# A change to a kernel

A Trainium2 kernel in Tile for eight cores. Each change is traced through the code before it is run; then its result is given, and at the end why.

## The inputs

From the reference program:

~~~python
D_MODEL = 1024
BATCH = 1
SEQ = 512
DEPTH = 1
D_PLE = 256
EPS = 1e-6
GLA_HEADS = 4
GLA_DK = 64
GLA_DV = 128
GLA_LOWRANK = 16
GLA_TAU = 16.0
GLA_CHUNK = 64
GLA_QK = GLA_HEADS * GLA_DK
GLA_V = GLA_HEADS * GLA_DV
CONV_WIDTH = D_MODEL // 2
CONV_K = 3
D_MIX = GLA_V + CONV_WIDTH
IN_SPLIT_SIZES = (GLA_QK, GLA_QK, GLA_V, GLA_V, GLA_LOWRANK, CONV_WIDTH, CONV_WIDTH, CONV_WIDTH)
D_IN = sum(IN_SPLIT_SIZES)
IN_SPLIT_POINTS = tuple(int(c) for c in np.cumsum(IN_SPLIT_SIZES)[:-1])
N_GROUPS = 4
EXPERTS_PER_GROUP = 4
N_EXPERTS = N_GROUPS * EXPERTS_PER_GROUP
TOP_K = 2
D_EXPERT = D_MODEL // 2
kernel_name = "hymba_gla_shortconv_hiermoe_ple"
_drawn_inputs = setup_float32
def setup_float32(seed: int = 0) -> dict:
    key = jax.random.key(0)
    ks = jax.random.split(key, 24)
    f32 = jnp.float32
    def nrm(k, shape, scale):
        return jax.random.normal(k, shape, f32) * scale
    def gain(k, shape):
        return 1.0 + 0.02 * jax.random.normal(k, shape, f32)
    L = DEPTH
    return {
        "x": nrm(ks[0], (BATCH, SEQ, D_MODEL), 1.0),
        "p": nrm(ks[1], (DEPTH, BATCH, SEQ, D_PLE), 1.0),
        "g_mix": gain(ks[2], (L, D_MODEL)),
        "w_in": nrm(ks[3], (L, D_MODEL, D_IN), D_MODEL ** -0.5),
        "w_gla_gate": nrm(ks[4], (L, GLA_LOWRANK, GLA_QK), GLA_LOWRANK ** -0.5),
        "b_gla_gate": nrm(ks[5], (L, GLA_QK), 0.1),
        "g_gla_out": gain(ks[6], (L, GLA_DV)),
        "w_conv": nrm(ks[7], (L, CONV_K, CONV_WIDTH), CONV_K ** -0.5),
        "w_out": nrm(ks[8], (L, D_MIX, D_MODEL), D_MIX ** -0.5),
        "g_moe": gain(ks[9], (L, D_MODEL)),
        "w_group": nrm(ks[10], (L, D_MODEL, N_GROUPS), D_MODEL ** -0.5),
        "b_group": nrm(ks[11], (L, N_GROUPS), 0.01),
        "w_router": nrm(ks[12], (L, D_MODEL, N_EXPERTS), D_MODEL ** -0.5),
        "b_router": nrm(ks[13], (L, N_EXPERTS), 0.01),
        "w_exp_gate": nrm(ks[14], (L, N_EXPERTS, D_MODEL, D_EXPERT), D_MODEL ** -0.5),
        "w_exp_up": nrm(ks[15], (L, N_EXPERTS, D_MODEL, D_EXPERT), D_MODEL ** -0.5),
        "w_exp_down": nrm(ks[16], (L, N_EXPERTS, D_EXPERT, D_MODEL), D_EXPERT ** -0.5),
        "g_ple": gain(ks[17], (L, D_MODEL)),
        "w_ple_gate": nrm(ks[18], (L, D_MODEL, D_MODEL), D_MODEL ** -0.5),
        "w_ple_proj": nrm(ks[19], (L, D_PLE, D_MODEL), D_PLE ** -0.5),
        "g_final": gain(ks[20], (D_MODEL,)),
    }
def setup_float32(seed=0):
    import zlib
    import numpy as np
    out = dict(_drawn_inputs(seed))
    spreads = {}
    factors = {'b_gla_gate': 2.73,
     'g_gla_out': 5.081,
     'g_moe': 3.58,
     'b_group': 4.377,
     'b_router': 8.0,
     'g_ple': 8.0,
     'g_final': 2.952}
    for name, (base, spread) in spreads.items():
        noise = np.random.default_rng([zlib.crc32(name.encode()), seed]).standard_normal(out[name].shape)
        drawn = base * np.exp(spread * noise) if base else spread * noise
        out[name] = __import__('jax').numpy.asarray(drawn.astype(out[name].dtype))
    for name, factor in factors.items():
        out[name] = (out[name] * factor).astype(out[name].dtype)
    return out
def setup_inputs():
    return {k: jnp.asarray(v).astype(jnp.bfloat16) for k, v in setup_float32(0).items()}
~~~

## The kernel

This version passes the check below. Parts that the changes do not touch are left out, as marked.

~~~python
import math
from concourse import bass, mybir
from concourse.libnrt import PhysicalAddress, get_dma_mask_from_physical, logical_to_physical_core_id
F32 = mybir.dt.float32
BF16 = mybir.dt.bfloat16
I32 = mybir.dt.int32
ALU = mybir.AluOpType
ACT = mybir.ActivationFunctionType
AX = mybir.AxisListType
GROUPS = [list(range(8))]
EPS = 1e-6
CAP = 96
GSCALE = 2.0 ** 80
def input_shard_spec():
    eight = ("core_a", "core_b", "hbm")
    return {
        "w_exp_gate": (None, eight, None, None),
        "w_exp_up": (None, eight, None, None),
        "w_exp_down": (None, eight, None, None),
    }
def kernel(tc, ins, outs):
    nc = tc.nc
    V, S, G, T, SP = nc.vector, nc.scalar, nc.gpsimd, nc.tensor, nc.sync
    out = outs[0][0]
    with tc.sbuf_pool(name="sb", bufs=1) as sb, tc.sbuf_pool(name="wk", bufs=2) as wk, \
# ... lines 26 to 29 left out
        def tile(shape, dt, name):
            return sb.tile(shape, dt, name=name, tag=shared.get(name, name))
        def mmt(dt=F32, cols=512):
            return pm.tile([128, cols], dt, name="mm", tag="mm")
        def mst(dt=F32, cols=512):
            return psm.tile([128, cols], dt, name="ms", tag="ms")
        def after(ins_, before, why="order"):
            tc.add_manual_dep(ins_.ins, before.ins.name, NOSYNC, reason=why)
        def trt(dt=BF16, cols=1024):
            return pt.tile([128, cols], dt, name="tr", tag="tr")
        NOSYNC = mybir.DependencyInfo(mybir.DependencyClass.NoSync, mybir.DependencyReason.DATA)
# ... lines 41 to 46 left out
        scrap = pw.tile([128, 512], F32, name="scrap")
        def warm(n, after=None):
            for _ in range(n):
                w = T.matmul(scrap[:], lhsT=ones[:], rhs=hot[:], start=True, stop=True)
                if after is not None:
                    tc.add_manual_dep(w.ins, after.ins.name, NOSYNC, reason="in the wait behind this one")
            return w
# ... lines 54 to 65 left out
        S.dma_start(out=rows[0:8, :], in_=ins["g_mix"][0].rearrange("(k p) -> k p", p=128))
        S.dma_start(out=rows[8:16, :], in_=ins["g_moe"][0].rearrange("(k p) -> k p", p=128))
        S.dma_start(out=rows[16:24, :], in_=ins["g_ple"][0].rearrange("(k p) -> k p", p=128))
# ... lines 69 to 96 left out
        gated = {}
        def load(event, dst, src):
            gated.setdefault(event, []).append(SP.dma_start(out=dst, in_=src))
        def fire(event, ins_):
            for d in gated.pop(event, ()):
                tc.add_manual_dep(d.ins, ins_.ins.name,
                                  mybir.DependencyInfo(mybir.DependencyClass.Sync, mybir.DependencyReason.DATA),
                                  reason="keep the DMA queues free for the exchange")
# ... lines 105 to 146 left out
        G.affine_select(out=idb[:], in_=ones[:], pattern=[[-1, 128]], compare_op=ALU.is_equal,
                        fill=0.0, base=0, channel_multiplier=1)
# ... lines 149 to 157 left out
        G.affine_select(out=causal[:], in_=ones[:], pattern=[[1, 128]], compare_op=ALU.is_ge,
                        fill=0.0, base=0, channel_multiplier=-1)
# ... lines 160 to 168 left out
        G.affine_select(out=strict[:], in_=ones[:], pattern=[[1, 128]], compare_op=ALU.is_gt,
                        fill=0.0, base=0, channel_multiplier=-1)
# ... lines 171 to 176 left out
        G.memset(eps_d[:], EPS)
        def rsqrt(dst, src, eps):
            V.tensor_scalar(dst, src, eps, None, ALU.add)
            G.tensor_tensor(dst, dst, mhalf[:, 0:dst.shape[1]], ALU.pow)
        def rsqrt_act(dst, src, eps, scale=1.0):
            S.activation(dst, src, ACT.Ln, bias=eps[:], scale=scale)
            return S.activation(dst, dst, ACT.Exp, scale=-0.5)
        cps = mst(BF16, 1024)
        one = T.transpose(cps[:, 0:24], rows[:], idb[0:24, 0:24])
# ... lines 186 to 189 left out
        gmix, gmoe, gple = cols[:, 0:8], cols[:, 8:16], cols[:, 16:24]
# ... lines 191 to 193 left out
        sq0 = wk.tile([128, 1024], BF16, name="sq")
        S.activation(sq0[:], xt[:, 0], ACT.Square, accum_out=rt[:, 0:1])
        sq1 = wk.tile([128, 1024], BF16, name="sq")
        one = V.scalar_tensor_tensor(sq1[:], xt[:, 1], 1.0, xt[:, 1], ALU.mult, ALU.mult, accum_out=rt[:, 1:2])
# ... lines 198 to 219 left out
        one = V.tensor_copy(xhf[:], tph[:, 0:16].rearrange("p (t k) -> p t k", t=2))
# ... lines 221 to 235 left out
        rB = tile([128, 258], F32, "rB")
        S.copy(rB[:, 2:258], prb[:, 0:256])
        pwg = mst()
        T.matmul(pwg[:, 0:128], lhsT=spread[:].rearrange("a c k -> a (c k)"),
                 rhs=wgate[:].unsqueeze(1).broadcast_to([16, 2, 64]), start=True, stop=True)
        wgf = tile([128, 128], F32, "wgf")
        V.tensor_copy(wgf[:], pwg[:, 0:128])
        tpr = mst(BF16, 1024)
        T.transpose(tpr[:, 0:5], rows2[:], idb[0:5, 0:5])
        V.tensor_copy(cols[:, 24:29], tpr[:, 0:5])
        V.tensor_scalar(gout[:], cols[:, 28:29], math.sqrt(128.0), None, ALU.mult)
        pa, pkq = mmt(), mmt()
        pc = [mmt(), mmt()]
        def step(t, i, kk, parts):
            first, last = t == 0 and i == 0, t == 1 and i == 7
            if "a" in parts:
                g = kk // 2
                T.matmul(pa[g * 32:(g + 1) * 32, 0:256], lhsT=wa[:, kk], rhs=hx[t][:, kk, 2:258],
                         start=(t == 0 and kk % 2 == 0), stop=(t == 1 and kk % 2 == 1), tile_position=(0, g * 32))
            if "k" in parts:
                T.matmul(pkq[:, 0:256], lhsT=wkq[:, kk], rhs=hx[t][:, kk, 2:258], start=first, stop=last)
            for n, part in enumerate("cu"):
                if part in parts:
                    T.matmul(pc[n][:, 0:258], lhsT=wcub[:, n, kk], rhs=hx[t][:, kk, 0:258], start=first, stop=last)
        for i in range(4):
            step(0, i, order[i], "k")
        for i in range(4, 8):
            step(0, i, order[i], "k")
            for c in (2 * i - 8, 2 * i - 7):
                step(0, c, order[c], "c")
        for i, kk in enumerate(order):
            step(0, i, kk, "u")
        for t in range(2):
            for i, kk in enumerate(order):
                step(t, i, kk, "a")
        for i, kk in enumerate(order):
            step(1, i, kk, "k")
        aT = tile([128, 256], F32, "aT")
        V.tensor_tensor(aT[:], pa[:, 0:256], rB[:, 2:258], ALU.mult)
        pz = trt(F32, 512)
        T.matmul(pz[:, 0:256], lhsT=wgf[:], rhs=aT[:], start=True, stop=True)
        for i, kk in enumerate(order):
            step(1, i, kk, "cu")
        prh = mst()
        T.matmul(prh[:, 0:16], lhsT=onesq[:], rhs=xhq[:].rearrange("p t k -> p (t k)"), start=True, stop=True)
        rh2 = tile([128, 2], F32, "rh2")
        V.tensor_reduce(out=rh2[:], in_=prh[:, 0:16].rearrange("p (t k) -> p t k", t=2), axis=AX.X, op=ALU.add)
        rsqrt(rh2[:], rh2[:], 1024 * EPS)
        V.tensor_scalar(rB[:, 0:2], rh2[:], 32.0, hm[:], ALU.mult, ALU.mult)
        kq = tile([128, 4, 64], F32, "kq")
        V.tensor_tensor(kq[:].rearrange("p n t -> p (n t)"), pkq[:, 0:256], rB[:, 2:258], ALU.mult)
        pb = mmt()
        n = 0
        for t in range(2):
            for k in range(8):
                T.matmul(pb[:, 0:256], lhsT=wcub[:, 2, k], rhs=hx[t][:, k, 2:258], start=(n == 0), stop=(n == 15))
                n += 1
        pc.append(pb)
        urgent = tc.high_priority()
        urgent.__enter__()
# ... lines 296 to 299 left out
        mn = tile([128, 256], F32, "mn")
        V.tensor_scalar(mn[:], pz[:, 0:256], bz, 0.0, ALU.add, ALU.min)
        cum = tile([128, 256], F32, "cum")
        V.tensor_tensor_scan(cum[:], mn[:], az[:], 0.0, ALU.add, ALU.subtract)
        cum4 = cum[:].rearrange("p (n t) -> p n t", n=4)
        ref = cum4[:, :, 31:32]
# ... lines 306 to 325 left out
        V.tensor_tensor(kcl[:], kcf[:], ex[:, 8:10].unsqueeze(2).broadcast_to([64, 2, 128]), ALU.mult)
        urgent.__exit__(None, None, None)
        V.tensor_scalar(ex[:, 4:8], ex[:, 4:8], hm[0:64, :], None, ALU.mult)
        qs = tile([64, 4, 64], F32, "qs")
        G.tensor_tensor(qs[:], qt[:], ex[:, 4:8].unsqueeze(2).broadcast_to([64, 4, 64]), ALU.mult)
# ... lines 331 to 335 left out
        with tc.collective(replica_groups=GROUPS, shared_outs=[every[:], ryc[:], ryg[:]], sems=3) as cc:
# ... lines 337 to 343 left out
            S.activation(cv[:], ue[:, 0:256], ACT.Copy, scale=wcv[:, 0:1])
            V.scalar_tensor_tensor(cv[:], ue[:, 1:257], wcv[:, 1:2], cv[:], ALU.mult, ALU.add)
            V.scalar_tensor_tensor(cv[:], ue[:, 2:258], wcv[:, 2:3], cv[:], ALU.mult, ALU.add)
            G.tensor_tensor(cv[:], cv[:], rB[:, 2:258], ALU.mult)
            V.tensor_tensor(cv[:], cv[:], pc[2][:, 0:256], ALU.mult)
            yc = tile([128, 2, 256], BF16, "yc")
            S.copy(yc[:, 0], cv[:])
            V.tensor_tensor(yc[:, 1], cv[:], yc[:, 0], ALU.subtract)
            inc = cc.remote_dma_broadcast_einops(
# ... lines 353 to 359 left out
            for m in range(2):
                q = mmt()
                n = 0
                for t in range(2):
# ... lines 364 to 368 left out
                if m == 0:
# ... lines 370 to 374 left out
                    kc = tile([128, 3, 64], F32, "kc")
                    S.copy(kc[:], tkv)
                    ps = trt(F32, 512)
                    psv = ps[:, 0:256].rearrange("p (m t) -> p m t", m=2)
                    for i in range(2):
                        T.matmul(psv[0:64, i, 0:64], lhsT=kt[:, 2 * i], rhs=qt[:, 2 * i], start=True, stop=True)
                        T.matmul(psv[0:64, i, 64:128], lhsT=kce[:, i], rhs=qt[:, 2 * i + 1], start=True, stop=True)
                        T.matmul(psv[64:128, i, 64:128], lhsT=kt[:, 2 * i + 1], rhs=qt[:, 2 * i + 1],
                                 start=True, stop=True)
                    V.tensor_tensor(sT[0:64], psv[0:64], causal[0:64].unsqueeze(1).broadcast_to([64, 2, 128]), ALU.mult)
                    V.tensor_tensor(sT[64:128, :, 64:128], psv[64:128, :, 64:128],
                                    causal[64:128, 64:128].unsqueeze(1).broadcast_to([64, 2, 64]), ALU.mult)
                    pu0 = mst()
                    T.matmul(pu0[0:64, 0:128], lhsT=kc[:, 2], rhs=v[:, 0], start=True, stop=True)
                    u0 = tile([64, 128], F32, "u0")
                    S.copy(u0[:], pu0[0:64, 0:128])
            pu = mst()
            for m in range(2):
# ... lines 393 to 398 left out
            cc.wait_inc(cc.sems[0], inc, acquire=[every[:]])
            po = [mmt() for m in range(2)]
            for m in range(2):
                one = T.matmul(po[m][:, 0:128], lhsT=sT[:, m], rhs=v[:, m], start=True, stop=False)
                after(one, pu_last)
            one = T.matmul(po[1][:, 0:128], lhsT=q2[:].rearrange("p n t -> p (n t)"), rhs=u0[:], start=False, stop=False)
            px = [mmt() for c in range(2)]
            C2 = [slice(0, 256), slice(256, 512)]
            def outproj(ry, steps, behind=None):
                rya = ry[:].rearrange("p (a b) c i -> p a b c i", b=2)
                for n in steps:
                    g, l, a = (1, 0)[n // 8], n // 4 % 2, n % 4
                    for h in range(2):
                        for b in range(2):
                            o = h * 64 + b * 32
                            for c in range(2):
                                one = T.matmul(px[c][o:o + 32, 0:256], lhsT=rya[:, a, b, l, :], tile_position=(0, o),
                                               rhs=wout[:, g * 4 + a, h * 512 + c * 256:h * 512 + (c + 1) * 256],
                                               start=(n == 0), stop=(n == 15))
                                if behind is not None:
                                    after(one, behind)
                return one
            outproj(ryc, range(0, 3))
            tpp = mst(BF16, 1024)
# ... lines 423 to 432 left out
            V.tensor_tensor(gs[:], gs[:], gg, ALU.mult)
            rs = every[:, bass.ds(peer_t, 1), :].rearrange("p a f -> p (a f)")
            ro = tile([128, 2], F32, "ro")
            sqo = tile([128, 2, 128], BF16, "sqo")
            yb = tile([128, 2, 128], F32, "yb")
            for m in range(2):
                po_last = T.matmul(po[m][:, 0:128], lhsT=qs[:, 2 * m:2 * m + 2].rearrange("p n t -> p (n t)"), rhs=rs,
                         start=False, stop=True)
                S.activation(sqo[:, m], po[m][:, 0:128], ACT.Square, accum_out=ro[:, m:m + 1])
                V.tensor_tensor(yb[:, m], po[m][:, 0:128], gs[:, m], ALU.mult)
            outproj(ryc, range(3, 8), po_last)
            rsqrt_act(ro[:], ro[:], eps_o)
            ty = [trt(F32, 512) for m in range(2)]
            yg = tile([128, 2, 256], BF16, "yg")
            for m in range(2):
                V.tensor_scalar(yb[:, m], yb[:, m], ro[:, m:m + 1], None, ALU.mult)
                ty_last = T.transpose(ty[m][:, 0:128], yb[:, m], idf[:])
            for c in range(2):
                ty_last = T.matmul(px[c][:, 0:256], lhsT=idb[:], rhs=xown[:, C2[c]], start=False, stop=False)
            warm(7, ty_last)
            for m in range(2):
                ms = slice(m * 128, (m + 1) * 128)
                if m == 0:
                    S.activation(yg[:, 0, ms], ty[m][:, 0:128], ACT.Copy, scale=gout[:])
                else:
                    V.tensor_scalar(yg[:, 0, ms], ty[m][:, 0:128], gout[:], None, ALU.mult)
            for m in range(2):
                ms = slice(m * 128, (m + 1) * 128)
                got = V.scalar_tensor_tensor(yg[:, 1, ms], ty[m][:, 0:128], gout[:], yg[:, 0, ms], ALU.mult, ALU.subtract)
            fire("y", got)
# ... lines 463 to 466 left out
        pair = tile([128, 128], F32, "pair")
        one = G.tensor_tensor(pair[:, 0:64], idf[:, 0:64], idf[:, 64:128], ALU.add)
        G.tensor_copy(pair[:, 64:128], pair[:, 0:64])
        fold = tile([128, 4, 64], BF16, "fold")
        G.memset(fold[:], 0.0)
        fold16 = tile([128, 16], F32, "fold16")
        one = V.tensor_reduce(out=fold16[:], in_=idf[:].rearrange("p (r i) -> p i r", i=16), axis=AX.X, op=ALU.add)
        after(one, got)
        for j in range(4):
            G.tensor_copy(fold[:, j, j * 16:(j + 1) * 16], fold16[:])
# ... lines 477 to 479 left out
        brf = tile([64, 20], F32, "brf")
        V.tensor_tensor(wrf[:], wrt[:], gmoe.unsqueeze(2).broadcast_to([128, 8, 20]), ALU.mult)
        V.tensor_scalar(wrf[:, :, 0:4], wrf[:, :, 0:4], GSCALE, None, ALU.mult)
        V.tensor_scalar(brf[:, 0:4], brt[:, 0:4], GSCALE, None, ALU.mult)
        V.tensor_copy(brf[:, 4:20], brt[:, 4:20])
        x1T = tile([128, 4, 128], F32, "x1T")
        ss1 = tile([128, 2], F32, "ss1")
        S.copy(x1[:, C2[0]], px[0][:, 0:256])
        got_x1 = V.tensor_copy(x1[:, C2[1]], px[1][:, 0:256])
        sq = wk.tile([128, 1024], BF16, name="sq")
        sq_a = S.activation(sq[:, 0:256], px[0][:, 0:256], ACT.Square, accum_out=ss1[:, 0:1])
        sq = wk.tile([128, 1024], BF16, name="sq")
        sq_v = V.scalar_tensor_tensor(sq[:, 0:256], px[1][:, 0:256], 1.0, x1[:, C2[1]], ALU.mult, ALU.mult,
                                      accum_out=ss1[:, 1:2])
        after(sq_v, got_x1)
        pr1 = mst()
        for c in range(2):
            px1 = trt(F32, 512)
            for i in range(2):
                got_tr = T.transpose(px1[:, i * 128:(i + 1) * 128], x1[:, c * 256 + i * 128:c * 256 + (i + 1) * 128], idf[:])
            px1v = px1[:, 0:256].rearrange("p (c n) -> p c n", c=2)
            if c == 0:
                after(S.copy(x1T[:, 0:2], px1v), sq_a)
            else:
                got_x1T = V.tensor_copy(x1T[:, 2:4], px1v)
                after(got_x1T, sq_v)
        for c in range(2):
            got_pr1 = T.matmul(pr1[:, 0:1], lhsT=pair[:], rhs=ss1[:, c:c + 1], start=(c == 0), stop=(c == 1))
            after(got_pr1, got_tr)
        r1 = tile([128, 1], F32, "r1")
        rsqrt_act(r1[:], pr1[:, 0:1], eps_d, 1.0 / 1024)
        hs = tile([128, 512], BF16, "hs")
        S.activation(hs[:, C2[0]], x1[:, C2[0]], ACT.Copy, scale=r1[:])
        after(V.tensor_scalar(hs[:, C2[1]], x1[:, C2[1]], r1[:], None, ALU.mult), got_x1T)
        hall = tile([128, 4, 1024], BF16, "hall")
        routed = []
        def route():
            plg = mmt()
            for n, c in enumerate(range(4)):
                for h in range(2):
                    last = T.matmul(plg[0:64, 0:20], lhsT=x1T[:, c, h * 64:(h + 1) * 64], rhs=wrf[:, h * 4 + c],
                             start=(h == 0 and n == 0), stop=(h == 1 and n == 3))
                    if n == 0:
                        after(last, got_pr1)
            routed.append(warm(4, last))
            lg = tile([64, 20], F32, "lg")
            V.scalar_tensor_tensor(lg[:], plg[0:64, 0:20], r1[0:64, :], brf[:], ALU.mult, ALU.add)
            gm = tile([64, 1], F32, "gm")
            V.tensor_reduce(out=gm[:], in_=lg[:, 0:4], axis=AX.X, op=ALU.max)
            ml = tile([64, 16], F32, "ml")
            V.scalar_tensor_tensor(ml[:].rearrange("p (g e) -> p g e", e=4),
                                   lg[:, 0:4].unsqueeze(2).broadcast_to([64, 4, 4]), gm[:],
                                   lg[:, 4:20].rearrange("p (g e) -> p g e", e=4), ALU.subtract, ALU.add)
            top = tile([64, 8], F32, "top")
            V.max(top[:], ml[:])
            gd = tile([64, 20], F32, "gd")
            V.tensor_scalar(gd[:, 0:4], lg[:, 0:4], gm[:], 1.0 / GSCALE, ALU.subtract, ALU.mult)
            V.tensor_scalar(gd[:, 4:20], ml[:], top[:, 0:1], None, ALU.subtract)
            ge = tile([64, 20], F32, "ge")
            last_exp = S.activation(ge[:], gd[:], ACT.Exp)
            gsum = tile([64, 2], F32, "gsum")
            V.tensor_reduce(out=gsum[:, 0:1], in_=ge[:, 0:4], axis=AX.X, op=ALU.add)
            comb = tile([64, 16], F32, "comb")
            V.scalar_tensor_tensor(comb[:], ml[:], top[:, 1:2], ge[:, 4:20], ALU.is_ge, ALU.mult, accum_out=gsum[:, 1:2])
# ... lines 544 to 546 left out
            tc.add_manual_dep(pre.ins, last_exp.ins.name,
                              mybir.DependencyInfo(mybir.DependencyClass.NoSync, mybir.DependencyReason.DATA),
                              reason="after the last exponential of the routing")
            return comb
        cmb = tile([128, 4, 2], F32, "cmb")
        with tc.collective(replica_groups=GROUPS, shared_outs=[hall[:], cmb[:]], sems=3) as cc:
            def send_h(h):
                cols = slice(h * 512, (h + 1) * 512)
                inc = cc.remote_dma_broadcast_einops(
                    hall[:, :, cols], hs[h * 64:(h + 1) * 64, :], remote_sem=cc.sems[h],
                    repeat="R (j i) d -> S (R i) j d", sizes={"j": 4, "i": 16})
                cc.wait_inc(cc.sems[h], inc, acquire=[hall[:, :, cols]])
# ... lines 559 to 566 left out
        for c in range(2):
            for h in range(2):
                one = T.matmul(px2[c][h * 64:(h + 1) * 64, 0:256], lhsT=idf[:, h * 64:(h + 1) * 64], rhs=x1[:, C2[c]],
                               start=True, stop=False)
                after(one, routed[0])
        def warm2(bank, n, behind, size=512):
            for _ in range(n):
                after(T.matmul(bank[:, 0:size], lhsT=ones[:], rhs=hot[:, 0:size], start=True, stop=True), behind)
        scrap1 = mmt()
        warm2(scrap1, 20, one, 96)
        selz = tile([128, 14], BF16, "selz")
        G.memset(selz[:, 0:6], 0.0)
        sel = selz[:, 6:14]
        cmbf = cmb[:].rearrange("p j e -> p (j e)")
        V.tensor_scalar(sel, cmbf, 0.0, None, ALU.is_gt)
        ppos = trt(F32, 512)
        T.matmul(ppos[:, 0:8], lhsT=strict[:], rhs=sel, start=True, stop=False)
        for j in range(1, 4):
            T.matmul(ppos[:, 0:8], lhsT=ones[:], rhs=selz[:, 6 - 2 * j:14 - 2 * j], start=False, stop=(j == 3))
        pcnt = ppos[:, 8:10]
        for j in range(4):
            got_pcnt = T.matmul(pcnt, lhsT=ones[:], rhs=sel[:, 2 * j:2 * j + 2], start=(j == 0), stop=(j == 3))
        warm2(scrap1, 10, got_pcnt, 96)
        off = tile([128, 8], F32, "off")
        V.tensor_scalar(off[:], cmbf, 0.0, 4096.0, ALU.is_le, ALU.mult)
        pos = tile([128, 8], F32, "pos")
        posb = tile([128, 8], BF16, "posb")
        V.tensor_tensor(posb[:], ppos[:, 0:8], off[:], ALU.add)
        V.tensor_tensor(pos[:], ppos[:, 0:8], off[:], ALU.add)
        most = tile([16, 1], F32, "most")
        got_most = V.tensor_reduce(out=most[:], in_=pcnt[0:16, :], axis=AX.X, op=ALU.max)
        ob = tile([128, 4, 1024], BF16, "ob")
        def fold_gain(kk, behind):
            one = V.tensor_scalar(wpg[:, kk], wpg[:, kk], gple[:, kk:kk + 1], None, ALU.mult)
            after(one, behind)
        def select(where, where_b):
            P = tile([128, 4, 2, CAP], BF16, "P")
            Pw = tile([128, 4, 256], BF16, "Pw")
            for j in range(4):
                got_P = V.tensor_tensor(P[:, j], iota[:, 0:CAP].unsqueeze(1).broadcast_to([128, 2, CAP]),
                                        where_b[:, 2 * j:2 * j + 2].unsqueeze(2).broadcast_to([128, 2, CAP]), ALU.is_equal)
            if where is pos:
                after(got_most, got_P)
            for j in range(4):
                for e in range(2):
                    G.tensor_scalar(Pw[:, j, e * CAP:(e + 1) * CAP], iota[:, 0:CAP], where[:, 2 * j + e:2 * j + e + 1],
                                    cmb[:, j, e:e + 1], ALU.is_equal, ALU.mult)
            G.tensor_copy(Pw[:, :, 192:256], Pw[:, :, 128:192])
            xg = tile([128, 8, 2, CAP], BF16, "xg")
            prev = None
            for k0 in range(0, 8, 4):
                qs4 = [mmt() if k0 == 0 or k > 1 else trt(F32, 512) for k in range(4)]
                for n in range(16):
                    for j, k in ((n // 4, n % 4) if k0 == 0 else (n % 4, 4 + n // 4),):
                        one = T.matmul(qs4[k - k0][:, 0:2 * CAP], lhsT=hall[:, j, k * 128:(k + 1) * 128],
                                       rhs=P[:, j].rearrange("p e s -> p (e s)"), start=(j == 0), stop=(j == 3))
                        if prev is not None:
                            after(one, prev)
                        prev = one
                        if j == 3:
                            d = xg[:, k].rearrange("p e s -> p (e s)")
                            if k % 2 == 0:
                                S.activation(d, qs4[k - k0][:, 0:2 * CAP], ACT.Copy, scale=gmoe[:, k:k + 1])
                            else:
                                V.tensor_scalar(d, qs4[k - k0][:, 0:2 * CAP], gmoe[:, k:k + 1], None, ALU.mult)
            return Pw, xg
        def spread_back(Pw, a, PT, behind=None):
            tq = trt()
            for j in range(4):
                one = T.transpose(tq[:, j * 128:(j + 1) * 128], Pw[:, j, a * 128:(a + 1) * 128], idb[:])
                if behind is not None:
                    after(one, behind)
            V.tensor_copy(PT[:, a], tq[:, 0:512])
        def down(hid, yy):
            q = mmt()
            for f in range(4):
                for h in range(2):
                    T.matmul(q[h * 64:(h + 1) * 64, :], lhsT=hid[:, 1, f, 32:96], rhs=wd[:, 1, f, h * 512:(h + 1) * 512],
                             start=(f == 0), stop=(f == 3), tile_position=(0, h * 64))
            S.copy(yy[:, 1024:1536], q[:])
            for h in range(2):
                q = mmt()
                for f in range(4):
                    for lo, n, e, s0 in ((0, 64, 0, 0), (64, 32, 0, 64), (96, 32, 1, 0)):
                        T.matmul(q[lo:lo + n, :], lhsT=hid[:, e, f, s0:s0 + n], rhs=wd[:, e, f, h * 512:(h + 1) * 512],
                                 start=(f == 0), stop=(f == 3), tile_position=(0, lo))
                if h == 0:
                    S.copy(yy[:, 0:512], q[:])
                else:
                    S.copy(yy[:, 768:1024], q[:, 256:512])
                    last = V.tensor_copy(yy[:, 512:768], q[:, 0:256])
            return last
        def experts(PT, yy):
            Pw, xg = select(pos, posb)
            hid = tile([128, 2, 4, CAP], BF16, "hid")
            for e in range(2):
                for f in range(4):
                    fs = slice(f * 128, (f + 1) * 128)
                    qg = mmt()
                    qu = mmt()
                    for k in range(8):
                        T.matmul(qg[:, 0:CAP], lhsT=wg[:, e, k, fs], rhs=xg[:, k, e], start=(k == 0), stop=(k == 7))
                    for k in range(8):
                        gu_last = T.matmul(qu[:, 0:CAP], lhsT=wu[:, e, k, fs], rhs=xg[:, k, e],
                                           start=(k == 0), stop=(k == 7))
                    sg = wk.tile([128, CAP], F32, name="sg")
                    S.activation(sg[:], qg[:, 0:CAP], ACT.Silu)
                    got = V.tensor_tensor(hid[:, e, f], sg[:], qu[:, 0:CAP], ALU.mult)
                    if e == 1:
                        fold_gain(f, got)
                        if f % 2 == 1:
                            spread_back(Pw, f // 2, PT, gu_last)
            return down(hid, yy)
        def more_experts(where, PT, yy):
            where_b = tile([128, 8], BF16, "where_b")
            V.tensor_scalar(where[:], where[:], float(-CAP), None, ALU.add)
            V.tensor_copy(where_b[:], where[:])
            Pw, xg = select(where, where_b)
            hid = tile([128, 2, 4, CAP], BF16, "hid")
            for e in range(2):
                qg, qu = mmt(), mmt()
                for k in range(8):
                    T.matmul(qg[0:CAP, :], lhsT=xg[:, k, e], rhs=wg[:, e, k], start=(k == 0), stop=(k == 7))
                    T.matmul(qu[0:CAP, :], lhsT=xg[:, k, e], rhs=wu[:, e, k], start=(k == 0), stop=(k == 7))
                sw = wk.tile([CAP, 512], F32, name="sw")
                S.activation(sw[:], qg[0:CAP, :], ACT.Silu)
                hw = wk.tile([CAP, 512], BF16, name="hw")
                V.tensor_tensor(hw[:], sw[:], qu[0:CAP, :], ALU.mult)
                tq = trt()
                for f in range(4):
                    T.transpose(tq[:, f * CAP:(f + 1) * CAP], hw[:, f * 128:(f + 1) * 128], idb[0:CAP, 0:CAP])
                V.tensor_copy(hid[:, e], tq[:, 0:4 * CAP].rearrange("p (f s) -> p f s", f=4))
                spread_back(Pw, e, PT)
            down(hid, yy)
        def scatter(j, PT, yy, dst, add=False):
            ts = slice(j * 128, (j + 1) * 128)
            pieces = ((0, 512), (512, 512)) if add or j < 3 else ((0, 512), (512, 256), (768, 256))
            qh = [mmt() for _ in pieces]
            T.matmul(qh[0][:], lhsT=PT[:, 0, ts], rhs=yy[:, 0:512], start=True, stop=False)
            for i, (lo, n) in enumerate(pieces):
                h = lo // 512
                T.matmul(qh[i][:, 0:n], lhsT=PT[h * 64:(h + 1) * 64, 1, ts],
                         rhs=yy[h * 64:(h + 1) * 64, 1024 + lo % 512:1024 + lo % 512 + n],
                         start=(h == 1), stop=(h == 0), tile_position=(h * 64, 0))
            for i, (lo, n) in list(enumerate(pieces))[1:]:
                T.matmul(qh[i][:, 0:n], lhsT=PT[:, 0, ts], rhs=yy[:, lo:lo + n], start=False, stop=True)
            if add:
                for h in range(2):
                    d = dst[:, h * 512:(h + 1) * 512]
                    V.tensor_tensor(d, qh[h][:], d, ALU.add)
                return None
            last = V.tensor_copy(dst[:, 0:512], qh[0][:])
            for i, (lo, n) in list(enumerate(pieces))[1:]:
                S.copy(dst[:, lo:lo + n], qh[i][:, 0:n])
            return last
        yy0 = tile([128, 1536], BF16, "yy")
        PT0 = tile([128, 2, 512], BF16, "PT")
        got_yy = experts(PT0, yy0)
        for kk in range(4, 6):
            fold_gain(kk, got_yy)
        rj = [tile([128, 1024], BF16, f"rj{j}") for j in range(4)]
        counts = tile([16, 8, 1], F32, "counts")
        with tc.collective(replica_groups=GROUPS, shared_outs=[counts[:]] + [t[:] for t in rj], sems=5) as cc:
            inc = cc.remote_dma_broadcast_einops(counts[:], most[:], remote_sem=cc.sems[4], repeat="R p f -> S p R f")
            cc.wait_inc(cc.sems[4], inc, acquire=[counts[:]])
            cnt = tile([1, 1], I32, "cnt")
            got_cnt = V.tensor_reduce(out=cnt[:], in_=counts[0:1].rearrange("p r f -> p (r f)"), axis=AX.X, op=ALU.max)
            incs = []
            for j in range(4):
                last = scatter(j, PT0, yy0, ob[:, j])
                if j == 0:
                    after(got_cnt, last)
                if j in (1, 2):
                    fold_gain(5 + j, last)
                incs.append(cc.remote_dma_broadcast_einops(
                    rj[j][:], ob[:, j], remote_sem=cc.sems[j], rearrange="R (S i) f -> S (R i) f", sizes={"i": 16}))
            for j in range(4):
                cc.wait_inc(cc.sems[j], incs[j], acquire=[rj[j][:]])
        ppp = mmt()
        for k in range(2):
            for h in range(2):
                T.matmul(ppp[h * 64:(h + 1) * 64, :], lhsT=pT[:, k], rhs=wpp[:, k, h * 512:(h + 1) * 512],
                         start=(k == 0), stop=(k == 1))
        pph = tile([128, 512], F32, "pph")
        S.activation(pph[:], ppp[:], ACT.Copy, scale=0.5)
        nmax = nc.values_load(cnt[0:1, 0:1], min_val=0, max_val=512)
        with tc.If(nmax > CAP):
            ovf = tile([128, 8, 1024], BF16, "ovf")
            ovy = tile([128, 2, 1024], BF16, "ovy")
            ovr = tile([128, 2, 1024], BF16, "ovr")
            rjx = [ovf[:, 5], ovf[:, 6], ovf[:, 7], ovr[:, 0]]
            where = tile([128, 8], F32, "where")
            V.tensor_copy(where[:], pos[:])
            V.memset(ovf[:, 1:5], 0.0)
            with tc.For_i(0, 511 // CAP):
                PTr = ovf[:, 0].rearrange("p (a t) -> p a t", a=2)
                yyr = ovy[:].rearrange("p a d -> p (a d)")
                more_experts(where, PTr, yyr)
                for j in range(4):
                    scatter(j, PTr, yyr, ovf[:, 1 + j], True)
            with tc.collective(replica_groups=GROUPS, shared_outs=rjx, sems=4) as cc:
                incs = []
                for j in range(4):
                    incs.append(cc.remote_dma_broadcast_einops(
                        rjx[j], ovf[:, 1 + j], remote_sem=cc.sems[j],
                        rearrange="R (S i) f -> S (R i) f", sizes={"i": 16}))
                for j in range(4):
                    cc.wait_inc(cc.sems[j], incs[j], acquire=[rjx[j]])
            for j in range(4):
                V.tensor_tensor(rj[j][:], rj[j][:], rjx[j], ALU.add)
        for j in range(4):
            for c in range(2):
                for h in range(2):
                    T.matmul(px2[c][h * 64:(h + 1) * 64, 0:256], lhsT=fold[:, j],
                             rhs=rj[j][:, h * 512 + c * 256:h * 512 + (c + 1) * 256], start=False, stop=(j == 3))
        scrap2 = mmt()
        x2b = tile([128, 512], BF16, "x2b")
        S.copy(x2b[:, C2[0]], px2[0][:, 0:256])
        V.tensor_copy(x2b[:, C2[1]], px2[1][:, 0:256])
        x2T = tile([128, 4, 128], BF16, "x2T")
        for c in range(2):
            t2 = trt()
            for i in range(2):
                got_t2 = T.transpose(t2[:, i * 128:(i + 1) * 128], x2b[:, c * 256 + i * 128:c * 256 + (i + 1) * 128], idb[:])
            if c == 0:
                S.copy(x2T[:, 0:2], t2[:, 0:256].rearrange("p (c n) -> p c n", c=2))
            else:
                V.tensor_copy(x2T[:, 2:4], t2[:, 0:256].rearrange("p (c n) -> p c n", c=2))
        warm2(scrap2, 2, got_t2)
        ss2 = tile([128, 2], F32, "ss2")
        for c in range(2):
            sq = wk.tile([128, 1024], BF16, name="sq")
            S.activation(sq[:, 0:256], px2[c][:, 0:256], ACT.Square, accum_out=ss2[:, c:c + 1])
        pr2 = trt(F32, 512)
        for c in range(2):
            T.matmul(pr2[:, 0:1], lhsT=pair[:], rhs=ss2[:, c:c + 1], start=(c == 0), stop=(c == 1))
        r2s = tile([128, 1], F32, "r2s")
        V.tensor_scalar(r2s[:], pr2[:, 0:1], 1024 * EPS, 1.0 / 256, ALU.add, ALU.mult)
        G.tensor_tensor(r2s[:], r2s[:], mhalf[:, 0:1], ALU.pow)
        th = tile([128, 512], F32, "th")
        x3 = tile([128, 512], F32, "x3")
        ss3 = tile([128, 2], F32, "ss3")
        x3g = tile([128, 512], F32, "x3g")
        for c in range(2):
            pgt = mmt()
            for n, kk in enumerate((0, 1, 4, 5, 2, 3, 6, 7)):
                for h in range(2):
                    got_gate = T.matmul(pgt[h * 64:(h + 1) * 64, 0:256], lhsT=x2T[:, kk % 4, (kk // 4) * 64:(kk // 4) * 64 + 64],
                             rhs=wpg[:, kk, h * 512 + c * 256:h * 512 + (c + 1) * 256], start=(n == 0), stop=(n == 7))
            last_tanh = S.activation(th[:, C2[c]], pgt[:, 0:256], ACT.Tanh, scale=r2s[:])
            V.scalar_tensor_tensor(th[:, C2[c]], th[:, C2[c]], 1.0, pph[:, C2[c]], ALU.add, ALU.mult)
            V.tensor_tensor(x3[:, C2[c]], th[:, C2[c]], px2[c][:, 0:256], ALU.add)
            sq = wk.tile([128, 1024], BF16, name="sq")
            V.scalar_tensor_tensor(sq[:, 0:256], x3[:, C2[c]], 1.0, x3[:, C2[c]], ALU.mult, ALU.mult,
                                   accum_out=ss3[:, c:c + 1])
            (G if c == 0 else V).tensor_tensor(x3g[:, C2[c]], x3[:, C2[c]], gfin[:, C2[c]], ALU.mult)
        warm2(scrap2, 6, got_gate)
        pre = S.preload_act_table_set("natural_log_exp_and_others")
        tc.add_manual_dep(pre.ins, last_tanh.ins.name, NOSYNC, reason="after the last tanh")
        pr3 = trt(F32, 512)
        for c in range(2):
            T.matmul(pr3[:, 0:1], lhsT=pair[:], rhs=ss3[:, c:c + 1], start=(c == 0), stop=(c == 1))
# ... lines 829 to 831 left out
        S.activation(fin[:, C2[0]], x3g[:, C2[0]], ACT.Copy, scale=r3[:])
        V.tensor_scalar(fin[:, C2[1]], x3g[:, C2[1]], r3[:], None, ALU.mult)
        allf = tile([128, 8, 512], BF16, "allf")
        with tc.collective(replica_groups=GROUPS, shared_outs=[allf[:]], sems=4) as cc:
            for arm in tc.SwitchCoreId([mybir.EngineType.Pool, mybir.EngineType.SP]):
# ... lines 837 to 841 left out
                for q in range(4):
                    rows_q = slice(q * 32, (q + 1) * 32)
                    cc.remote_dma(allf[rows_q, rank], fin[rows_q], remote_sem=cc.sems[q], pid=pa.pnc,
                                  routing_id=pa.rid, dma_engine_mask=masks[rank])
# ... lines 846 to 854 left out
~~~

## The check

Each version is built for the chip and then run in the instruction-level simulator with its race detector on. The run must end, and the outputs must be finite and agree with the reference within bounds. A version can fail by a data race, a semaphore race, a deadlock, NaN or inf, wrong values, a read of memory that it has not written, or a refusal by the build. The simulator fills memory that was never written with NaN and refuses most reads of bytes that still belong to an earlier tile. Tile gives a tile its slot at its first write; tiles of one tag take their slots in the order in which the code first writes them, while other ready work may be reordered; a deadlock over slots is found when the kernel is built. The race detector takes semaphore waits and drains, with what follows from them, as order. Queue order serves between TensorE's matmuls and transposes, except in the row-tile case below; on another engine it does not order a compute instruction's write after an earlier compute instruction's read, whatever the distance. It also counts as data races, when nothing orders them, two engines on one PSUM bank and 32-partition quadrant, reads included; two matmuls from different row tiles of one tiling mode into one bank and quadrant; and two Pool instructions in which different Q7 cores both read or both write the same 16 partitions, the cores being counted from each operand's start partition. A wait on an engine's compute instruction covers its earlier compute instructions. Most reads of SBUF or PSUM bytes last written under another tensor's name are refused, padding included.

## Change 1, to the kernel above

~~~diff
--- before.py
+++ after.py
@@ -611,7 +611,6 @@
                 for e in range(2):
                     G.tensor_scalar(Pw[:, j, e * CAP:(e + 1) * CAP], iota[:, 0:CAP], where[:, 2 * j + e:2 * j + e + 1],
                                     cmb[:, j, e:e + 1], ALU.is_equal, ALU.mult)
-            G.tensor_copy(Pw[:, :, 192:256], Pw[:, :, 128:192])
             xg = tile([128, 8, 2, CAP], BF16, "xg")
             prev = None
             for k0 in range(0, 8, 4):
@@ -628,7 +627,8 @@
                             if k % 2 == 0:
                                 S.activation(d, qs4[k - k0][:, 0:2 * CAP], ACT.Copy, scale=gmoe[:, k:k + 1])
                             else:
-                                V.tensor_scalar(d, qs4[k - k0][:, 0:2 * CAP], gmoe[:, k:k + 1], None, ALU.mult)
+                                got_xg = V.tensor_scalar(d, qs4[k - k0][:, 0:2 * CAP], gmoe[:, k:k + 1], None, ALU.mult)
+            after(V.tensor_copy(Pw[:, :, 192:256], Pw[:, :, 128:192]), got_xg)
             return Pw, xg
         def spread_back(Pw, a, PT, behind=None):
             tq = trt()
@@ -647,7 +647,7 @@
             for h in range(2):
                 q = mmt()
                 for f in range(4):
-                    for lo, n, e, s0 in ((0, 64, 0, 0), (64, 32, 0, 64), (96, 32, 1, 0)):
+                    for lo, n, e, s0 in ((0, 32, 0, 0), (32, 32, 0, 32), (64, 32, 0, 64), (96, 32, 1, 0)):
                         T.matmul(q[lo:lo + n, :], lhsT=hid[:, e, f, s0:s0 + n], rhs=wd[:, e, f, h * 512:(h + 1) * 512],
                                  start=(f == 0), stop=(f == 3), tile_position=(0, lo))
                 if h == 0:
@@ -702,14 +702,14 @@
             ts = slice(j * 128, (j + 1) * 128)
             pieces = ((0, 512), (512, 512)) if add or j < 3 else ((0, 512), (512, 256), (768, 256))
             qh = [mmt() for _ in pieces]
-            T.matmul(qh[0][:], lhsT=PT[:, 0, ts], rhs=yy[:, 0:512], start=True, stop=False)
-            for i, (lo, n) in enumerate(pieces):
-                h = lo // 512
-                T.matmul(qh[i][:, 0:n], lhsT=PT[h * 64:(h + 1) * 64, 1, ts],
-                         rhs=yy[h * 64:(h + 1) * 64, 1024 + lo % 512:1024 + lo % 512 + n],
-                         start=(h == 1), stop=(h == 0), tile_position=(h * 64, 0))
-            for i, (lo, n) in list(enumerate(pieces))[1:]:
-                T.matmul(qh[i][:, 0:n], lhsT=PT[:, 0, ts], rhs=yy[:, lo:lo + n], start=False, stop=True)
+            for step in range(3):
+                for r in range(2):
+                    rs = slice(r * 64, (r + 1) * 64)
+                    for i, (lo, n) in enumerate(pieces):
+                        if lo // 512 == (r + step) % 2 if step < 2 else lo // 512 == r:
+                            src = lo if step < 2 else 1024 + lo % 512
+                            T.matmul(qh[i][:, 0:n], lhsT=PT[rs, step // 2, ts], rhs=yy[rs, src:src + n],
+                                     start=(step == 0), stop=(step == 2), tile_position=(r * 64, 0))
             if add:
                 for h in range(2):
                     d = dst[:, h * 512:(h + 1) * 512]
~~~

### Trace

1. The diff, hunk by hunk.
 - `select`, first part: removes `G.tensor_copy(Pw[:, :, 192:256], Pw[:, :, 128:192])`. Buffer `Pw`, [128, 4, 256] BF16, SBUF.
 - `select`, second part: names the odd-k evacuation `got_xg` and puts the same copy on Vector, ordered behind it.
 - `down`: the 64-wide piece `(0, 64, 0, 0)` becomes `(0, 32, 0, 0)` and `(32, 32, 0, 32)`. PSUM tag "mm", output partitions of `q`, column positions 0 and 32.
 - `scatter`: three groups of matmuls become a loop over `step`, `r` and `pieces`, each matmul contracting 64 rows at `tile_position=(r * 64, 0)`. PSUM tiles `qh[i]` (tag "mm"), operands `PT` and `yy`. No tag, shape or semaphore changes.

2. The moved copy, and who writes its source. Columns 0 to 191 of `Pw` come from `G.tensor_scalar(Pw[:, j, e * CAP:(e + 1) * CAP], ...)`, eight Pool instructions for j = 0..3 and e = 0, 1. With CAP = 96, e = 1 fills columns 96 to 191, so the source 128:192 is its slots 32 to 95. Those bytes are written under the name `Pw` before the copy in code order. Could Vector read them too early? The producer is now on another engine, and Tile tracks the read after write and emits the semaphore wait. The destination 192:256 is read later by `T.transpose(tq[...], Pw[:, j, a * 128:(a + 1) * 128], idb[:])` with a = 1, which follows in code order and gets its own wait. Both operands are BF16 in SBUF with 4 x 64 elements, legal on Vector.

3. Is `got_xg` always bound, and can `after` close a cycle? The last pass has k0 = 4 and n = 12..15 gives k = 7 with j = n % 4 = 3 at n = 15. Since 7 is odd, `got_xg` is the Vector evacuation of k = 7. The edge runs from an earlier Vector instruction to a later one. The copy also waits for Pool, whose inputs `iota`, `where` and `cmb` do not depend on anything behind the copy. The xg evacuations are ahead of it. No cycle is visible, and the same holds in `more_experts`, where `where` is written before `select` is called.

4. The `down` hunk. For each f the matmuls now write q[0:32], q[32:64], q[64:96] and q[96:128], with lhsT slots e = 0: 0..31, 32..63, 64..95, and e = 1: 0..31. That is the same set of rows as before, since the old first piece took slots 0..63. Each contracts all 128 partitions from row 0, so only the column tile differs. Does a start in one piece clear another piece's bits? By the Trainium skill's PSUM page, a first matmul clears the whole bank but only in the quadrants written. Each piece owns exactly one quadrant, and f = 0 starts it and f = 3 stops it. At f = 1, q[32:64] adds to its own quadrant. The same page lets different column tiles reach disjoint partitions of one bank at once. This hunk holds.

5. The new `scatter`, arithmetic first. The condition parses as `(lo // 512 == (r + step) % 2) if step < 2 else (lo // 512 == r)`. With j = 0, pieces are (0, 512) and (512, 512), and the emitted order is:
 - step 0: r = 0 into qh[0], start; r = 1 into qh[1], start.
 - step 1: r = 0 into qh[1]; r = 1 into qh[0].
 - step 2: r = 0 into qh[0], stop; r = 1 into qh[1], stop.
 For qh[0], rows 0:64 and 64:128 of `PT[:, 0]` against `yy[:, 0:512]` sum to the former full contraction, and step 2 adds `PT[0:64, 1]` against `yy[0:64, 1024:1536]`, as formerly with h = 0. qh[1] mirrors it. For j = 3, the pieces at 512 and 768 both have lo // 512 = 1; their step 2 sources are 1024..1279 and 1280..1535, inside the 1536 columns. Values and flags agree with the old sum when executed in order.

6. Are the operands legal? `lhsT=PT[rs, step // 2, ts]` and `rhs=yy[rs, src:src + n]` start at partition 0 or 64, and the row position r * 64 matches. The output is 128 partitions by at most 512 fp32, one bank. `step` and `rs` are local to `scatter` and do not touch the outer names.

7. Which row tiles meet in one bank? Formerly qh[0] received a full 128-row matmul and then one from row tile 0; qh[1] received one from row tile 64 and then a full one. Each bank saw only one 64-row tile. Now qh[0] receives row tile 0 (step 0), row tile 64 (step 1) and row tile 0 (step 2). qh[1] receives 64, 0, 64. All of them use the same tiling mode, 64 rows by 128 columns, and write all four quadrants of the bank.

8. Is anything ordering qh[0]'s step 0 write before its step 1 write? Between them stand only r = 1 into qh[1] and r = 0 into qh[1], on the same queue, with no intervening consumer: the evacuation `last = V.tensor_copy(dst[:, 0:512], qh[0][:])` comes after all of them. Tile gives two TensorE instructions queue order only. The PSUM page states that different row tiles may not access one bank at the same time, that software must synchronise them, and that the collision raises an error, or at small widths silently wrong sums. Matmuls of different row tiles can be in flight together.

9. Could a wait acquired for another reason separate them? The operands `PT0` and `yy0` are complete before the first of these matmuls, and the second bank's slot wait, if any, is on an older "mm" tile's evacuation rather than on the qh[0] write just issued. No step 1 instruction needs an engine that has read a step 0 result. The alternation keeps neighbouring matmuls on different banks, but that spaces the two writes only by issue, not by a completion wait. The check counts this pair as a data race, and queue order does not serve across row tiles of one tiling mode in one bank and quadrant.

10. Is this path run? `scatter(j, PT0, yy0, ob[:, j])` is called for j = 0..3 outside any condition, so the pair appears at j = 0 on every core, whatever the routing counts. At j = 3, qh[1] and qh[2] each repeat the pattern. The overflow path with `add=True` repeats it too, if taken.

11. Weighing. The Vector copy, the 32-wide pieces and the arithmetic all close, and the lines left out do not lie between the matmuls of `scatter`. The one fault is certain on every schedule: step 0 and step 1 write one bank and its quadrants from row tiles 0 and 64 with nothing between but the queue. The forecast is a data race on the PSUM bank of qh[0] in the first `scatter`.

Verdict before the run: it fails with a data race (chance of passing: 5 in 100).

### Result

The version failed with a data race.

~~~text
concourse.bass_interp.WorkerRaceCondition: Worker process crashed during simulation: 1 (exit code 1), 2 (exit code 1), 3 (exit code 1), 4 (exit code 1), 5 (exit code 1), 6 (exit code 1), 7 (exit code 1), 8 (exit code 1)
Worker 1 raised bass_rust.PsumBankConflict: PSUM bank conflict (core 0): PE WRITE(mm_1154) and the earlier PE WRITE(mm_1154) both use PSUM bank 5, partitions 0-31, and nothing orders them: the earlier instruction is PE instruction #1101 and engine PE is only synchronized with PE instructions through #1067. PSUM collision: two Tensor Engine matmuls from different row tiles (stationary operands at SBUF partitions 0 and 64, tiling mode 64x128) write the same PSUM bank quadrant (partitions 0-127 and 0-127) without ordering. The PE array runs different row tiles of one tiling mode concurrently; on  [cut]
Prior Instruction I-1156 :  PE Matmult wait:S[Activation_88]>=51 out=[dt.float32@mm_1154_set:[[512, 128], [1, 512]]] in=[dt.bfloat16@yy_843_set:[[1536, 64], [1, 512]], dt.bfloat16@PT_844_set:[[1024, 64], [1, 128]]] start_tensor_calc=True stop_tensor_calc=False tile_size=(64, 128) tile_position=(0, 0) ldweights=False  layer=timed_kernel
Current Instruction I-1159 :  PE Matmult out=[dt.float32@mm_1154_set:[[512, 128], [1, 512]]] in=[dt.bfloat16@yy_843_set+98304:[[1536, 64], [1, 512]], dt.bfloat16@PT_844_set+65536:[[1024, 64], [1, 128]]] start_tensor_calc=False stop_tensor_calc=False tile_size=(64, 128) tile_position=(64, 0) ldweights=False  layer=timed_kernel
Prior Instruction Traceback:
File "kernel.py", line 736, in kernel
last = scatter(j, PT0, yy0, ob[:, j])
File "kernel.py", line 711, in scatter
T.matmul(qh[i][:, 0:n], lhsT=PT[rs, step // 2, ts], rhs=yy[rs, src:src + n],
~~~

## Trying a fix

Steps 7 and 8 found it: I-1156 is step 0 into `qh[0]` from row tile 0, I-1159 step 1 from row tile 64, both mm_1154 in bank 5, with PE synchronized only through #1067. To give each bank a single 64-row tile, `PT[:, 0]` must contract at full height.

~~~diff
--- before.py
+++ after.py
@@ -703,12 +703,12 @@
             pieces = ((0, 512), (512, 512)) if add or j < 3 else ((0, 512), (512, 256), (768, 256))
             qh = [mmt() for _ in pieces]
-            for step in range(3):
-                for r in range(2):
-                    rs = slice(r * 64, (r + 1) * 64)
-                    for i, (lo, n) in enumerate(pieces):
-                        if lo // 512 == (r + step) % 2 if step < 2 else lo // 512 == r:
-                            src = lo if step < 2 else 1024 + lo % 512
-                            T.matmul(qh[i][:, 0:n], lhsT=PT[rs, step // 2, ts], rhs=yy[rs, src:src + n],
-                                     start=(step == 0), stop=(step == 2), tile_position=(r * 64, 0))
+            for i, (lo, n) in enumerate(pieces):
+                T.matmul(qh[i][:, 0:n], lhsT=PT[:, 0, ts], rhs=yy[:, lo:lo + n], start=True, stop=False)
+            for i, (lo, n) in enumerate(pieces):
+                r = lo // 512
+                rs = slice(r * 64, (r + 1) * 64)
+                src = 1024 + lo % 512
+                T.matmul(qh[i][:, 0:n], lhsT=PT[rs, 1, ts], rhs=yy[rs, src:src + n],
+                         start=False, stop=True, tile_position=(r * 64, 0))
             if add:
                 for h in range(2):
~~~

Each bank now gets one full-height start and one 64-row stop: row tile 0 for `qh[0]`, row tile 64 for `qh[1]` and `qh[2]`. No bank sees both row tiles, in the overflow path either. The new order puts the full matmul before the row-64 one; the original had the reverse and passed. Slot order and sums are unchanged. A second fault in the Vector copy or the 32-wide pieces could still show, but both trace cleanly. Chance of passing: 90 in 100.

The patched version passed the check.

The run confirms that the patched version passes, with the Vector copy and the 32-wide pieces in place, though no run tested either alone; it was not run on a chip. The patch cures the fault and gives up the row split of `PT[:, 0]`. The cause's "must contract at full height" is too strong: a separate bank for each row tile, summed on Vector, would also separate the writes.

## Why change 1 failed

The deciding rule, in the check and the message, is that queue order does not serve across row tiles of one tiling mode that write one PSUM bank and quadrant. Before the change no `qh` tile of `scatter` met two 64-row tiles: each had one, beside a full-row matmul. A chip is exposed too: the Trainium skill's PSUM page requires software to synchronise such writes and reports error 1004 at four or more columns; here there are 512.

The trace in hindsight. Steps 7 and 8 decided it.

Step 9 has two false phrases. "The alternation keeps neighbouring matmuls on different banks": the emission order in step 5 is `qh[0]`, `qh[1]`, `qh[1]`, `qh[0]`, `qh[0]`, `qh[1]`, so the second and third share a bank from row tiles 64 and 0, and so do the fourth and fifth. "The operands `PT0` and `yy0` are complete before the first of these matmuls": the first needs only `yy[0:64, 0:512]` of `yy0`, and its printed wait is on Activation alone; Vector's write of `yy[:, 512:768]`, the last copy in `down`, is not waited for there.

The bound in the message settles step 9's doubt about a chance wait. That the second and third matmuls were not reported first is likely reordering; the message does not show it.

To carry over. When a matmul's contraction is split into row tiles, list for each PSUM bank and quadrant the row positions that write it, in emission order; two different ones of one tiling mode need a wait or an explicit drain between them, which the queue does not give.
